# A change to a kernel

A Trainium2 kernel in raw Bass. Each change is traced through the code before it is run; then its result is given, and at the end why.

## The inputs

From the reference program:

~~~python
D_MODEL = 1024
BATCH = 1
SEQ = 512
DEPTH = 2
CHUNK = 64
N_META = 16
PAD_FRONT = 128 - N_META
Q_BLOCK = 128
NORM_EPS = 1e-6
NEG_INF = -1e30
A_HEADS = 8
A_DIM = 64
IDX_HEADS = 8
IDX_DIM = 64
IDX_SCALE = (IDX_DIM ** -0.5) * (IDX_HEADS ** -0.5)
TOPK_MAX = 256
B_HEADS = 4
B_DK = 64
B_DV = 128
GLA_GATE_RANK = 16
GLA_TAU = 16.0
C_HEADS = 4
C_DK = 64
C_DV = 128
ROPE_BASE = 10000.0
D_HEADS = 8
D_DIM = 64
REL_BUCKETS = 32
REL_MAX_DIST = 128
SPLIT_AB = (A_HEADS * A_DIM, A_HEADS * A_DIM, A_HEADS * A_DIM, A_HEADS * A_DIM,
            IDX_HEADS * IDX_DIM, IDX_DIM, IDX_HEADS,
            B_HEADS * B_DK, B_HEADS * B_DK, B_HEADS * B_DV, B_HEADS * B_DV, GLA_GATE_RANK)
SPLIT_CD = (C_HEADS * C_DK, C_HEADS * C_DK, C_HEADS * C_DV, C_HEADS * C_DV,
            D_HEADS * D_DIM, D_HEADS * D_DIM, D_HEADS * D_DIM, D_HEADS * D_DIM)
W_AB = sum(SPLIT_AB)
W_CD = sum(SPLIT_CD)
MIX_AB = A_HEADS * A_DIM + B_HEADS * B_DV
N_EVEN = (DEPTH + 1) // 2
def setup_inputs(seed=0):
    out = dict(first_inputs(seed))
    for name, value in second_inputs(seed + 1).items():
        if name != "x":
            out[name + "_2"] = value
    return out
def setup_inputs(seed=0):
    import zlib
    import numpy as np
    out = dict(_drawn_inputs(seed))
    spreads = {}
    factors = {'rel_bias': 6.849,
     'a_q_a_norm_2': 8.0,
     'a_kv_a_norm_2': 6.006,
     'a_q_head_norm_2': 8.0,
     'a_k_head_norm_2': 8.0,
     'ffn2_norm_2': 8.0,
     'a_pool_scale_2': 7.666}
    for name, (base, spread) in spreads.items():
        noise = np.random.default_rng([zlib.crc32(name.encode()), seed]).standard_normal(out[name].shape)
        drawn = base * np.exp(spread * noise) if base else spread * noise
        out[name] = __import__('jax').numpy.asarray(drawn.astype(out[name].dtype))
    for name, factor in factors.items():
        out[name] = (out[name] * factor).astype(out[name].dtype)
    return out
~~~

## The kernel

This version passes the check below. Parts that the changes do not touch are left out, as marked.

~~~python
import numpy as np
import concourse.bass as bass
from concourse import mybir
from contextlib import ExitStack
F32 = mybir.dt.float32
F32R = mybir.dt.float32r
BF16 = mybir.dt.bfloat16
ALU = mybir.AluOpType
ACT = mybir.ActivationFunctionType
AX = mybir.AxisListType
P = 128
D = 1024
KT = D // P
# ... lines 14 to 21 left out
BC = 256
# ... lines 23 to 36 left out
GROUPS = ((0, 8), (8, 8), (16, 6))
SEVEN_FROM = 4
QT, QN = KT // 2, SEQ // 2
LEFT = ("A11", "S1", "S2", "S4", "S3", "A12", "A22")
# ... lines 41 to 116 left out
def weight_plan():
    blocks, first = [], {}
    def add(name, weight, layer, row0, nrows, col0, ncols, evac, form="F", bank=None):
        first[name] = len(blocks)
        for c in range(col0, col0 + ncols, BC):
            w = min(BC, col0 + ncols - c)
            n = (NT + (form == "T1")) if form[0] == "T" else -(-w // P) * (1 + (form == "H"))
            j = n * ((c - col0) // BC)
# ... lines 125 to 152 left out
    def ffn(n, which, layer):
        first[f"ffn{n}"] = len(blocks)
        for t0, nt in GROUPS:
            for q in range(nt // 2):
                c = (t0 + 2 * q) * P
                if t0 + 2 * q >= SEVEN_FROM:
                    blocks.append(Block((f"ffn{which}_w_gate_2", layer), (0, D), [(c, BC, 0)], "DD", "S", [0, 0]))
                else:
                    blocks.append(Block((f"ffn{which}_w_gate_2", layer), (0, D), [(c, BC, 0)], "DD", "F", [0, 1]))
                blocks.append(Block((f"ffn{which}_w_up_2", layer), (0, D), [(c, BC, 0)], "DD", "F", [6, 7]))
            for q in range(D // BC):
                blocks.append(Block((f"ffn{which}_w_down_2", layer), (t0 * P, nt * P), [(q * BC, BC, 0)], "DD", "F",
                                    [4 + 2 * (q % 2), 5 + 2 * (q % 2)] if t0 != GROUPS[-1][0] else None))
# ... lines 166 to 176 left out
    for q in range(D // BC):
        for part, ev in ((1, "DD"), (2, "DD"), (0, "DD")):
            blocks.append(Block(("c_w_in_2", 0), (0, D), [(part * D + q * BC, BC, 0)], ev))
# ... lines 180 to 184 left out
    for b in blocks:
        b.unit0 = unit
        for i, e in enumerate(b.evac):
# ... lines 188 to 205 left out
LOW_BEFORE, HIGH_BEFORE, SEVENS = [0], [0], []
for _b, _blk in enumerate(BLOCKS):
    LOW_BEFORE.append(LOW_BEFORE[-1] + (len(LEFT) if _blk.form == "S" else -(-_blk.kts // 2)))
    HIGH_BEFORE.append(HIGH_BEFORE[-1] + (len(LEFT) if _blk.form == "S" else 1))
# ... lines 210 to 213 left out
def program(nc, inp, const_in, buckets_in, out, bias_line):
    ctx = ExitStack()
    sems = {}
    def S(name):
        if name not in sems:
            sems[name] = ctx.enter_context(nc.semaphore(name))
        return sems[name]
    ps = ctx.enter_context(nc.psum_tensor("ps", [P, 8, 512], F32))
# ... lines 222 to 225 left out
    raw = at("raw", 4224, [P, 2, KT, BC])
    wh = at("wh", 8320, [P, 2, KT, BC], F32R)
    wl = at("wl", 12416, [P, 2, KT, BC], F32R)
# ... lines 229 to 341 left out
    lat_squares = at("lat_squares", 51032, [P, 2, SEQ])
    qtT = at("qtT", XA, [P, HEADS, SEQ])
    qtok = at("qtok", XB, [P, NT, HEADS * MQK])
    sq = at("sq", 23808, [P, HEADS * MQK])
    qroot = at("qroot", 24832, [P, NT, HEADS])
    kroot = at("kroot", 24864, [P, NT, HEADS])
    mmx = at("mmx", 24896, [P, 2 + 2 * HEADS, 1])
    ropet = at("ropet", 28016, [P, 4, HEADS, ROPE // 2])
    ktT = at("ktT", 29744, [P, HEADS, SEQ])
    mlg = at("mlg", 33840, [P, 2, SEQ])
    mpt = at("mpt", 34864, [P, 4, SEQ])
    ksq = at("ksq", 34864, [P, NT, HEADS * HD])
    ktok = at("ktok", 36912, [P, 2, HEADS * MQK])
    mweighed = at("mweighed", 38448, [P, 512])
    mfactors = at("mfactors", 38960, [P, 512])
    krr = at("krr", 39472, [P, NT, ROPE])
    bf = at("bf", 34432, [P, KT, SEQ])
    thi = at("thi", 34432, [P, 4, QT, QN], F32R)
    tsum = at("tsum", 30336, [P, 4, QT, QN])
    tlo = at("tlo", 30336, [P, 4, QT, QN], F32R)
    swh = at("swh", 38528, [P, 3, QT, P], F32R)
    swl = at("swl", 40064, [P, 3, QT, P], F32R)
    ssum = at("ssum", 41600, [P, 4, QT, P])
    xs = at("xs", 43648, [P, 3, QN])
    gcb = at("gcb", 29744, [P, 2, SEQ])
    cu = at("cu", 30768, [P, 2, SEQ + 2])
    cy = at("cy", 31800, [P, 2, SEQ])
    rsq = at("rsq", 32824, [P, SEQ])
    xo = at("xo", 29744, [P, NT, D])
    xcols = slice(META, T)
    order = ["ab", "cd", "ffn0", "mla", "qlat", "kvlat", "ffn1", "ffn2", "conv", "ffn3"]
    LATE = ["ab", "cd", "ffn0", "mla", "ffn1", "ffn2", "conv", "ffn3"]
    LATE_GAIN = {"ab": ROW_AT["norm_g"], "cd": ROW_AT["norm_g"] + 8, "ffn0": NROWS, "mla": ROW_AT["mix_norm_2"], "ffn1": ROW_AT["ffn2_norm_2"],
                 "ffn2": ROW_AT["ffn1_norm_2"] + 8, "conv": ROW_AT["mix_norm_2"] + 8, "ffn3": ROW_AT["ffn2_norm_2"] + 8}
    mixh = lambda m: MH[:, m, :]
    mixl = lambda m: ML[:, m, :]
    mixparts = {"gla": lambda m: (MH[:, m:m + 4, :], ML[:, m:m + 4, :]), "dsa": lambda m: (MH[:, m:m + 4, :], ML[:, m:m + 4, :]),
                "ret": lambda m: (MHr, MLr),
                "mla": lambda m: (GH[:, m:m + 4, :], GL[:, m:m + 4, :])}
    tiles_before, roots_before = {}, {}
    tiles = roots = 0
    for i_, name in enumerate(order):
        tiles_before[name], roots_before[name] = (i_, tiles), roots
        tiles += {"qlat": 3, "kvlat": 2}.get(name, KT)
        roots += 2 if name == "ffn0" else 1
    def banks(b0, width, rows=P):
        return ps[0:rows, b0:b0 + 2, 0:width // 2]
    def halves(ap, width):
        return ap.rearrange("p (a b) -> p a b", a=2) if len(ap.shape) == 2 else ap
    RAWC = []
    c = [0, 0]
    for i_, blk in enumerate(BLOCKS):
        n_dma = len(blk.cols)
        c[i_ % 2] += 16 * n_dma
        RAWC.append(c[i_ % 2])
    def load_block(sp, b):
        blk = BLOCKS[b]
        if b >= 2:
            sp.wait_ge(S("weights_low"), LOW_BEFORE[b - 1])
        w = inp[blk.weight[0]][blk.weight[1]]
        r0, nr = blk.rows
        for c0, n, to in blk.cols:
            src = w[r0:r0 + nr, c0:c0 + n].rearrange("(k p) c -> p k c", p=P)
            sp.dma_start(raw[:, b % 2, 0:blk.kts, to:to + n], src).then_inc(S(f"raw_ready_{b % 2}"), 16)
    def blk_cols(b):
        blk = BLOCKS[b]
        c0, n, to = blk.cols[-1]
        return to + n
    def seven_raw(b, name):
        row, col = int(name[1]) - 1, int(name[2]) - 1
        return raw[:, b % 2, QT * col:QT * col + QT, P * row:P * row + P]
    def seven_full(b, name):
        return seven_raw(b, name) if name[0] == "A" else ssum[:, int(name[1]) - 1, :, :]
    def seven_left(b, name, tile, extra):
        if name[0] == "A":
            row, col = int(name[1]) - 1, int(name[2]) - 1
            return tile[:, b % 2, QT * col:QT * col + QT, P * row:P * row + P]
        return tile[:, b % 2, 0:QT, P:2 * P] if name == "S1" else extra[:, int(name[1]) - 2, :, :]
    def seven_right(name, plain, formed):
        if name[0] == "B":
# ... lines 422 to 452 stand in the diff
        u, n = BLOCKS[b].unit0, SEVENS.index(b)
        for j, (left, right) in enumerate(zip(LEFT, RIGHT)):
            pe.wait_ge(S("weights_low"), LOW_BEFORE[b] + j + 1)
            if left == "A11":
                wait_slot(pe, u)
            elif left in ("S2", "S4", "S3"):
                pe.wait_ge(S("gate_copy"), 3 * n + ("S2", "S4", "S3").index(left) + 1)
            elif left == "A22":
                pe.wait_ge(S("gate_mid"), n + 1)
            if first and right[0] == "T":
                pe.wait_ge(S("formed_low"), 4 * f + T_ORDER.index(right) + 1)
            o = ps[:, ACCUMULATOR[j], 0:QN]
            for k in range(QT):
                for x, (w, e, plain, formed) in enumerate(((wh, swh, NH2, thi), (wh, swh, NL2, tlo), (wl, swl, NH2, thi))):
                    last = nc.tensor.matmul(o, seven_left(b, left, w, e)[:, k, :], seven_right(right, plain, formed)[:, k, :],
                                            start=left in ("A11", "S1", "A12") and k == 0 and x == 0,
                                            stop=k == QT - 1 and x == 2, skip_group_check=True)
            if left in ("A12", "A22"):
                last.then_inc(S("unit_done"), 1)
            else:
                last.then_inc(S("gate_product"), 1)
    def seven_copy(act, b):
        n = SEVENS.index(b)
        for x, bank in enumerate((0, 1, 0)):
            act.wait_ge(S("gate_product"), 5 * n + x + 1)
            nc.scalar.activation(xs[:, x, :], ps[:, bank, 0:QN], ACT.Copy).then_inc(S("gate_copy"), 1)
    def seven_dve(dve, b, r):
        n, u = SEVENS.index(b), BLOCKS[b].unit0
        dve.wait_ge(S("gate_product"), 5 * n + 4)
        dve.wait_ge(S("gate_copy"), 3 * n + 3)
        step(dve, nc.vector.tensor_tensor(ps[:, 1, 0:QN], ps[:, 1, 0:QN], xs[:, 2, :], ALU.add))
        dve.wait_ge(S("gate_product"), 5 * n + 5)
        nc.vector.tensor_tensor(ps[:, 1, QN:SEQ], ps[:, 0, 0:QN], xs[:, 1, :], ALU.add).then_inc(S("gate_mid"), 1)
        dve.wait_ge(S("gate_mid"), n + 1)
        dve.wait_ge(S("unit_done"), u + 1)
        step(dve, nc.vector.tensor_tensor(ps[:, 2, 0:QN], ps[:, 2, 0:QN], xs[:, 0, :], ALU.add))
        nc.vector.tensor_tensor(sg[:, 0, 0:QN], ps[:, 2, 0:QN], r[:, 0:QN], ALU.mult)
        nc.vector.tensor_tensor(sg[:, 0, QN:SEQ], ps[:, 1, 0:QN], r[:, QN:SEQ], ALU.mult).then_inc(S("evac_dve"), 1)
        dve.wait_ge(S("unit_done"), u + 2)
        nc.vector.tensor_tensor(sg[:, 1, 0:QN], ps[:, 0, 0:QN], r[:, 0:QN], ALU.mult)
        nc.vector.tensor_tensor(sg[:, 1, QN:SEQ], ps[:, 1, QN:SEQ], r[:, QN:SEQ], ALU.mult).then_inc(S("evac_dve"), 1)
    def formed_base_act(act, f):
        g0 = LATE_GAIN[f"ffn{f}"]
        for m in range(KT):
            nc.scalar.activation(bf[:, m, :], H[:, m, META:T], ACT.Copy, scale=gain[:, g0 + m:g0 + m + 1]).then_inc(S("formed_base"), 1)
    def formed_sums_dve(dve, f, names):
        b = lambda row, col: bf[:, QT * row - QT:QT * row, QN * col - QN:QN * col]
        t = lambda name: tsum[:, T_ORDER.index(name), :, :]
        sums = {"T1": (b(1, 2), b(1, 1), 1), "T3": (b(2, 2), b(1, 2), 1), "T2": (b(2, 2), t("T1"), 1), "T4": (b(2, 1), t("T2"), 3)}
        dve.wait_ge(S("formed_base"), KT * f + KT)
        for name in names:
            p0, p1, after = sums[name]
            if name in ("T2", "T4"):
                dve.wait_ge(S("formed_sum"), 4 * f + after)
            nc.vector.tensor_tensor(t(name), p0, p1, ALU.subtract).then_inc(S("formed_sum"), 1)
    def formed_high_act(act, f):
        act.wait_ge(S("formed_sum"), 4 * f + 4)
        for j in range(4):
            nc.scalar.activation(thi[:, j, :, :], tsum[:, j, :, :], ACT.Copy).then_inc(S("formed_high"), 1)
    def formed_low_dve(dve, f):
        for j in range(4):
            dve.wait_ge(S("formed_high"), 4 * f + j + 1)
            nc.vector.tensor_tensor(tlo[:, j, :, :], tsum[:, j, :, :], thi[:, j, :, :].bitcast(F32), ALU.subtract).then_inc(S("formed_low"), 1)
    def split_high(act, b):
        if b >= len(BLOCKS):
            return
        if BLOCKS[b].form == "S":
            seven_high(act, b)
            return
        act.wait_ge(S(f"raw_ready_{b % 2}"), RAWC[b])
        if b >= 2:
            act.wait_ge(S("unit_done"), units_before(b - 1))
        k, w = BLOCKS[b].kts, blk_cols(b)
        nc.scalar.activation(wh[:, b % 2, 0:k, 0:w], raw[:, b % 2, 0:k, 0:w], ACT.Copy).then_inc(S("weights_high"), 1)
    def split_first_high(act, h):
        ks = slice(4 * h, 4 * h + 4)
        act.wait_ge(S("raw_ready_0" if h else "raw_first"), 16)
# ... lines 530 to 536 stand in the diff
            pool.wait_ge(S("weights_high"), HIGH_BEFORE[b + 1])
        k, w = BLOCKS[b].kts, blk_cols(b)
        for k0 in range(0, k, 2):
            if b == 0 and k0 % 4 == 0:
                pool.wait_ge(S("weights_high" if k0 else "first_high"), 1)
            ks = slice(k0, min(k, k0 + 2))
            nc.gpsimd.tensor_tensor(wl[:, b % 2, ks, 0:w], raw[:, b % 2, ks, 0:w], wh[:, b % 2, ks, 0:w].bitcast(F32), ALU.subtract).then_inc(S("weights_low"), 1)
    def wait_slot(pe, u):
        for v in UNITS[u][3]:
            e, n = UNITS[v][0:2]
            pe.wait_ge(S("evac_act" if e == "A" else "evac_dve"), n)
    def gemm_k(pe, b, i, k, hi, lo):
        blk = BLOCKS[b]
        s, total = b % 2, blk_cols(b)
        bank = bank_of(blk.unit0 + i)
        for n, (w, x) in enumerate(((wh, hi), (wh, lo), (wl, hi))):
            start, stop = k == 0 and n == 0, k == blk.kts - 1 and n == 2
            if blk.form == "W":
                m0, m1 = i * P, min(total, i * P + P)
                for h in range(2):
                    last = nc.tensor.matmul(ps[0:m1 - m0, bank + h, 0:T // 2], w[:, s, k, m0:m1],
                                            x(k)[:, h * (T // 2):(h + 1) * (T // 2)], start=start, stop=stop)
            elif blk.form == "H":
                m0, c0 = i // 2 * P, i % 2 * (T // 2)
                last = nc.tensor.matmul(ps[:, bank, 0:T // 2], w[:, s, k, m0:m0 + P], x(k)[:, c0:c0 + T // 2], start=start, stop=stop)
            elif blk.form == "F":
                m0, m1 = i * P, min(total, i * P + P)
                last = nc.tensor.matmul(ps[0:m1 - m0, bank, 0:SEQ], w[:, s, k, m0:m1], x(k), start=start, stop=stop)
            else:
                c0, n_tok = token_tile(i) if blk.form == "T1" else (i * P, P)
                last = nc.tensor.matmul(ps[0:n_tok, bank, 0:total], x(k)[:, c0:c0 + n_tok], w[:, s, k, 0:total], start=start, stop=stop)
        if k == blk.kts - 1:
            last.then_inc(S("unit_done"), 1)
    def gemm_halves(pe, b, hi, lo, ready):
        blk = BLOCKS[b]
        pe.wait_ge(S("weights_low"), LOW_BEFORE[b + 1])
        for i in range(2):
            wait_slot(pe, blk.unit0 + i)
        wide = blk.form == "W"
        w = T // 2 if wide else SEQ // 2
        for h in range(2):
            ready(pe, h)
            for i in range(2):
                bank = bank_of(blk.unit0 + i)
                o = ps[:, bank + h, 0:w] if wide else ps[:, bank, h * w:(h + 1) * w]
                for k in range(blk.kts):
                    for n, (weights, x) in enumerate(((wh, hi), (wh, lo), (wl, hi))):
                        last = nc.tensor.matmul(o, weights[:, b % 2, k, i * P:(i + 1) * P], x(k)[:, h * w:(h + 1) * w],
                                                start=k == 0 and n == 0, stop=k == blk.kts - 1 and n == 2)
                if h:
                    last.then_inc(S("unit_done"), 1)
    def unit_steps(pe, units, hi, lo):
        for b, i in units:
            wait_slot(pe, BLOCKS[b].unit0 + i)
            for k in range(BLOCKS[b].kts):
                if i == 0 and k % 2 == 0:
                    pe.wait_ge(S("weights_low"), low_count(b, k))
                gemm_k(pe, b, i, k, hi, lo)
                yield
    SUMS_AT = {"cd": (1, 3), "ffn0": (1, KT - 1)}
    def gemm(pe, b, hi, lo, ready=None, sums=None):
        blk = BLOCKS[b]
        for i in range(len(blk.evac)):
            wait_slot(pe, blk.unit0 + i)
            for k in range(blk.kts):
                if i == 0 and k % 2 == 0:
                    pe.wait_ge(S("weights_low"), low_count(b, k))
                if i == 0 and ready:
                    ready(k)
                gemm_k(pe, b, i, k, hi, lo)
                if sums and (i, k) == SUMS_AT.get(sums, (0, KT - 1)):
                    late_sum_pe(pe, sums)
    H_READY = {"cd": evacs_before(FIRST["out_dsa"], "D"), "ffn0": evacs_before(FIRST["out_sb"], "D"),
               "mla": evacs_before(FIRST["mla_in"], "D") - KT, "ffn1": evacs_before(FIRST["mla_out"], "D"),
               "ffn2": evacs_before(FIRST["ffn2"], "D") - KT, "conv": evacs_before(FIRST["conv_in"], "D") - KT,
               "ffn3": evacs_before(FIRST["conv_out"], "D")}
    def late_src(name, m):
        return H[:, m, :] if name in ("ab", "cd") else H[:, m, META:T]
    def late_pair(name, m):
        return (NH1[:, m, :], NL1[:, m, :]) if name in ("ab", "cd") else (NH2[:, m, :], NL2[:, m, :])
    def late_square_at(name, m):
        return tmp[:, m % 2, 0:T] if name in ("ab", "cd") else ps[:, 6 + m % 2, :]
    def late_high(act, name, m):
# ... lines 620 to 626 left out
        nc.scalar.activation(late_pair(name, m)[0], late_src(name, m), ACT.Copy, scale=g).then_inc(S("norm_high"), 1)
# ... lines 628 to 647 left out
    def late_low(dve, name, m):
# ... lines 649 to 651 left out
        nc.vector.scalar_tensor_tensor(out=lo, in0=late_src(name, m), scalar=g, in1=hi.bitcast(F32), op0=ALU.mult,
                                       op1=ALU.subtract).then_inc(S("norm_low"), 1)
# ... lines 654 to 719 left out
    def lat_act(act, m):
        n = tiles_before["qlat"][1] + m
        act.wait_ge(S("evac_dve"), UNITS[BLOCKS[FIRST["mla_in"]].unit0 + LAT_UNIT[m]][1])
        nc.scalar.activation(lath[:, m, :], lat_src(m), ACT.Copy, scale=lat_gain(m)).then_inc(S("norm_high"), 1)
# ... lines 724 to 726 left out
    def lat_dve(dve, m):
        n = tiles_before["qlat"][1] + m
        dve.wait_ge(S("norm_high"), n + 1)
        nc.vector.scalar_tensor_tensor(out=latl[:, m, :], in0=lat_src(m), scalar=lat_gain(m), in1=lath[:, m, :].bitcast(F32), op0=ALU.mult,
                                       op1=ALU.subtract).then_inc(S("norm_low"), 1)
# ... lines 732 to 784 left out
    def gate_low(dve, tag, i, tile0, tile, off=0):
# ... lines 786 to 790 left out
        nc.vector.tensor_tensor(lo[:, :, c0:c0 + n], t4, hi[:, :, c0:c0 + n].bitcast(F32), ALU.subtract).then_inc(S(tag + "_mix_low"), 1)
    def gate_act(act, tag, i, tile0, tile, off=0):
# ... lines 793 to 796 left out
        nc.scalar.activation(mixparts[tag](tile0)[0][:, :, c0:c0 + n], t4, ACT.Copy).then_inc(S(tag + "_mix_high"), 1)
# ... lines 798 to 831 left out
    def soft_pe(pe, A, ready):
# ... lines 833 to 864 left out
        def values(i):
# ... lines 866 to 875 left out
            for x, kt in enumerate(kts):
# ... lines 877 to 988 left out
    def soft_act(act, A, ready):
# ... lines 990 to 1003 left out
        def turned(i):
# ... lines 1005 to 1009 left out
            nc.scalar.activation(A.probs(i)[:, 0:t * P], ps[:, A.turn_at[i % len(A.turn_at)], 0:t * P], ACT.Copy).then_inc(S(tg + "_turned_out"), 1)
# ... lines 1011 to 1013 left out
                turned(i - 1)
            if A.between:
                A.between(act, i)
            if i % HEADS == 2 and i > 2:
                gate_act(act, tg, i // HEADS - 1, A.tile0, A.tiles[i // HEADS - 1], A.off)
        turned(N - 1)
        gate_act(act, tg, len(A.tiles) - 1, A.tile0, A.tiles[-1], A.off)
    AFTER = ("mla", "ffn2", "conv", None)
    def ffn_blocks(f):
        b = FIRST[f"ffn{f}"]
        for t0, nt in GROUPS:
            yield b, t0, nt // 2
            b += nt + D // BC
    def ffn_act(act, f):
        late_root_act(act, f"ffn{f}")
        formed_base_act(act, f)
        for b0, t0, pairs in ffn_blocks(f):
            if BLOCKS[b0].form == "S":
                seven_copy(act, b0)
            for p_ in range(pairs):
                u = BLOCKS[b0 + 2 * p_].unit0
                if BLOCKS[b0 + 2 * p_].form == "S":
                    split_high(act, b0 + 2 * p_ + 2)
                for i in range(2):
                    act.wait_ge(S("evac_dve"), UNITS[u + i][1])
                    nc.scalar.activation(sg[:, i, :], sg[:, i, :], ACT.Silu).then_inc(S("gate_silu"), 1)
                if BLOCKS[b0 + 2 * p_].form != "S":
                    split_high(act, b0 + 2 * p_ + 2)
                for i in range(2):
                    act.wait_ge(S("hidden"), FT * f + t0 + 2 * p_ + i + 1)
                    nc.scalar.activation(GH[:, 2 * p_ + i, :], tmp[:, i, 0:SEQ], ACT.Copy).then_inc(S("hidden_high"), 1)
                if p_ + 1 < pairs and BLOCKS[b0 + 2 * p_ + 2].form == "S":
                    seven_copy(act, b0 + 2 * p_ + 2)
                split_high(act, b0 + 2 * p_ + 3)
                if t0 + p_ == 0:
                    formed_high_act(act, f)
            for q in range(D // BC):
                if t0 == GROUPS[-1][0] and AFTER[f]:
                    late_pair_act(act, AFTER[f], q, b0 + 2 * pairs + q + 2)
                else:
                    split_high(act, b0 + 2 * pairs + q + 2)
    def ffn_dve(dve, f):
        late_scale_dve(dve, f"ffn{f}")
        r = both[:, :] if f == 0 else rstd[:, 0:SEQ]
        for b0, t0, pairs in ffn_blocks(f):
            for p_ in range(pairs):
                u = BLOCKS[b0 + 2 * p_].unit0
                done = FT * f + t0 + 2 * p_
                following = b0 + 2 * p_ + 2 if p_ + 1 < pairs and BLOCKS[b0 + 2 * p_ + 2].form == "S" else None
                if BLOCKS[b0 + 2 * p_].form == "S":
                    seven_dve(dve, b0 + 2 * p_, r)
                    if following:
                        seven_sums_dve(dve, following)
                else:
                    for i in range(2):
                        dve.wait_ge(S("unit_done"), u + i + 1)
                        nc.vector.tensor_tensor(sg[:, i, :], ps[:, bank_of(u + i), :], r, ALU.mult).then_inc(S("evac_dve"), 1)
                    if p_ == 0:
                        formed_sums_dve(dve, f, ("T1", "T3", "T2", "T4"))
                    else:
                        formed_low_dve(dve, f)
                    if following:
                        seven_sums_dve(dve, following)
                if f == 0 and t0 == 0 and p_ >= 2:
                    if p_ == 2:
                        dve.wait_ge(S("norm_root"), roots_before["ffn0"] + 2)
                        step(dve, nc.vector.reciprocal(rstd[:, 0:SEQ], rstd[:, 0:SEQ]))
                    for m in range(4 * (p_ - 2), 4 * (p_ - 2) + 4):
                        final_gain_dve(dve, m)
                for i in range(2):
                    dve.wait_ge(S("unit_done"), u + i + 3)
                    nc.vector.tensor_tensor(tmp[:, i, 0:SEQ], ps[:, bank_of(u + 2 + i), :], r, ALU.mult).then_inc(S("evac_dve"), 1)
                    dve.wait_ge(S("evac_dve"), UNITS[u + 2 + i][1])
                    dve.wait_ge(S("gate_silu"), 16 + done + i + 1)
                    nc.vector.tensor_tensor(tmp[:, i, 0:SEQ], sg[:, i, :], tmp[:, i, 0:SEQ], ALU.mult).then_inc(S("hidden"), 1)
                    dve.wait_ge(S("hidden_high"), done + i + 1)
                    nc.vector.tensor_tensor(GL[:, 2 * p_ + i, :], tmp[:, i, 0:SEQ], GH[:, 2 * p_ + i, :].bitcast(F32),
                                            ALU.subtract).then_inc(S("hidden_low"), 1)
            for m in range(KT):
                u = BLOCKS[b0 + 2 * pairs].unit0 + m
# ... lines 1094 to 1101 stand in the diff
                        late_add(dve, AFTER[f], m - 1)
            if t0 == GROUPS[-1][0] and AFTER[f]:
                late_add(dve, AFTER[f], KT - 1)
    def ffn_pe(pe, f):
        n2, l2, g2, gl2 = (lambda m: NH2[:, m, :]), (lambda m: NL2[:, m, :]), (lambda m: GH[:, m, :]), (lambda m: GL[:, m, :])
        for b0, t0, pairs in ffn_blocks(f):
            first = t0 == 0
            for j in range(2 * pairs):
                if BLOCKS[b0 + j].form == "S":
                    seven_pe(pe, b0 + j, f, first and t0 + j == SEVEN_FROM)
                    continue
                gemm(pe, b0 + j, n2, l2, late_ready(pe, f"ffn{f}") if first and j == 0 else None,
                     f"ffn{f}" if first and j == 0 else None)
            low0 = FT * f + t0
            for q in range(D // BC):
                gemm(pe, b0 + 2 * pairs + q, g2, gl2, (lambda k: pe.wait_ge(S("hidden_low"), low0 + k + 1)) if q == 0 else None)
    M_IN, Q_UP, KV_UP, P_OUT, M_OUT, F1 = (FIRST[n] for n in ("mla_in", "q_up", "kv_up", "out_pool", "mla_out", "ffn1"))
    C_IN, CV_OUT = FIRST["conv_in"], FIRST["conv_out"]
    def heads96(ap):
        return ap.rearrange("p (h e) -> p h e", h=HEADS)
    out_pool = [(P_OUT + q, i) for q in range(4) for i in range(2)]
    MLA_KSTEPS = [1] * 16 + [0] * 16
    MLA_ENDS = [3, 7, 11, 15]
    def out_pool_dve(dve, u):
        b, x = out_pool[u]
        dve.wait_ge(S("unit_done"), BLOCKS[b].unit0 + x + 1)
        nc.vector.tensor_tensor(H[:, u, META:T], ps[:, bank_of(BLOCKS[b].unit0 + x), :], H[:, u, META:T], ALU.add).then_inc(S("evac_dve"), 1)
    def mla_between(eng, i):
        if eng is act_e[0] and i == 2:
            split_high(eng, P_OUT + 3)
        if i - 1 in MLA_ENDS:
            u = 4 + MLA_ENDS.index(i - 1)
            if eng is dve_e[0]:
                out_pool_dve(eng, u)
            elif u % 2:
                split_high(act_e[0], out_pool[u][0] + 2)
    mla = Soft("mla", [1, 2, 3, 4], lambda h, c0, n: qtT[0:MQK, h, c0:c0 + n], lambda h, c0, n: ktT[0:MQK, h, c0:c0 + n],
               lambda kt, h: kvtok[:, kt - 1, h * P + HD:(h + 1) * P], lambda t: P * t, lambda t, n, h: qroot[0:n, t - 1, h:h + 1],
               lambda dve, i, t, h, n, w: const("causal", SEQ - P * t, w), META, mlg, mpt, mweighed, mfactors, mmx, None, 4, False, ((0, 1), (4, 6), None, (5, 7)),
               None, mla_between, one_bank=True, negated=True)
    def second_sp(sp):
        sp.wait_ge(S("unit_done"), units_before(FIRST["second"]))
        sp.dma_start(K[2][:, :], const_in[2]).then_inc(S("side_in"), 16)
        sp.dma_start(wpool[:, :, :], inp["a_w_pool_2"][0].rearrange("g c d -> c g d")).then_inc(S("side_in"), 16)
        for i, name in enumerate(("a_q_head_norm_2", "a_k_head_norm_2")):
            sp.dma_start(head_gain[:, i, :], inp[name][0:1, :].broadcast_to([P, MQK])).then_inc(S("side_in"), 16)
            sp.dma_start(gain_at_row[0:HD, i:i + 1], inp[name][0:1, 0:HD].rearrange("a d -> d a")).then_inc(S("side_in"), 16)
        for b in range(FIRST["second"] + 2, len(BLOCKS)):
            load_block(sp, b)
        for t in range(NT):
            sp.wait_ge(S("out_copied"), 2 * t + 2)
            sp.dma_start(out[0, t * P:(t + 1) * P, :], xo[:, t, :]).then_inc(S("out_stored"), 16)
        sp.wait_ge(S("out_stored"), 16 * NT)
    def second_pool(pool):
        for b in range(FIRST["second"], len(BLOCKS)):
            split_low(pool, b)
    def second_act(act):
        ffn_act(act, 0)
        late_root_act(act, "mla")
        lat_act(act, 0)
        lat_act(act, 1)
        split_high(act, M_IN + 2)
        lat_act(act, 2)
        split_high(act, M_IN + 3)
        lat_act(act, 3)
        lat_act(act, 4)
        split_high(act, M_IN + 4)
        split_high(act, M_IN + 5)
        lat_root_act(act)
        act.wait_ge(S("kr_turned"), 1)
        nc.scalar.activation(krt[:, :, :], ps[:, 5, 0:NT * ROPE].rearrange("p (t e) -> p t e", t=NT), ACT.Copy).then_inc(S("kr_out"), 1)
        split_high(act, M_IN + 6)
        act.wait_ge(S("parts_ready"), 3)
        def up_evict(b):
            for i in range(NT):
                u = BLOCKS[b].unit0 + i
                act.wait_ge(S("unit_done"), u + 1)
                if b >= Q_UP:
                    dst, r = qtok[:, i, (b - Q_UP) * BC:(b - Q_UP + 1) * BC], rl[:, i:i + 1]
                else:
                    dst, r = kvtok[:, i, (b - KV_UP) * BC:(b - KV_UP + 1) * BC], rl[:, NT + i:NT + i + 1]
                nc.scalar.activation(dst, ps[:, bank_of(u), 0:BC], ACT.Copy, scale=r).then_inc(S("evac_act"), 1)
# ... lines 1184 to 1189 left out
        def heads_out(n):
            dst, which, j = (ktT, 1, n) if n < NT else (qtT, 0, n - NT)
            act.wait_ge(S("head_turned"), 2 * n + 2)
            for g in range(2):
                nc.scalar.activation(dst[0:MQK, 4 * g:4 * g + 4, j * P:(j + 1) * P], ps[0:MQK, 4 + 2 * (n % 2) + g, :].rearrange("p (h c) -> p h c", h=4),
                                     ACT.Copy, scale=gain_at_row[:, which:which + 1]).then_inc(S("head_out"), 1)
        for g in range(4):
            up_evict(KV_UP + g)
        for g in range(4):
            act.wait_ge(S("pool_scaled"), g + 1)
            nc.scalar.activation(GH[:, g, :], tmp[:, g % 2, 0:SEQ], ACT.Copy).then_inc(S("pool_high"), 1)
# ... lines 1201 to 1232 left out
        for q in range(4):
            for j in range(3):
                b = C_IN + 3 * q + j
                if j == 2:
                    for i in range(2):
                        act.wait_ge(S("evac_dve"), UNITS[BLOCKS[b].unit0 + i][1])
                        nc.scalar.activation(GH[:, 2 * q + i, :], tmp[:, i, 0:SEQ], ACT.Copy).then_inc(S("conv_high"), 1)
# ... lines 1240 to 1242 left out
    def rope_tables_dve(dve):
# ... lines 1244 to 1248 left out
        for which, tab in ((0, qtab), (1, ktab)):
            for x, (name, g0) in enumerate((("mcos", HD), ("msin", HD + half), ("mcos", HD + half), ("msin", HD))):
# ... lines 1251 to 1253 left out
    def rope_dve(dve, x1, x2, o1, o2, tab, tmps):
# ... lines 1255 to 1258 left out
        nc.vector.tensor_tensor(o1, tmps[0], tmps[1], ALU.subtract)
# ... lines 1260 to 1292 left out
    def pool_dve(dve, g):
# ... lines 1294 to 1302 left out
        nc.vector.scalar_tensor_tensor(out=ut[:, g, :], in0=src, scalar=1.0 / (2 << g), in1=ut[:, g, :], op0=ALU.mult,
                                       op1=ALU.subtract).then_inc(S("pooled"), 1)
        dve.wait_ge(S("pooled"), g + 1)
    def pool_out_dve(dve):
        for g in range(4):
# ... lines 1308 to 1313 left out
            nc.vector.tensor_tensor(GL[:, g, :], tmp[:, g % 2, 0:SEQ], GH[:, g, :].bitcast(F32), ALU.subtract).then_inc(S("pool_low"), 1)
    def second_dve(dve):
# ... lines 1316 to 1318 left out
        def in_evict(x):
            u = BLOCKS[M_IN].unit0 + x
            n = ROPE if x == 3 else P
            dst = kr[:, :] if x == 3 else ut[:, x - 6, :] if x >= 6 else lat_src(LAT_UNIT.index(x))
            dve.wait_ge(S("unit_done"), u + 1)
            nc.vector.tensor_tensor(dst, ps[0:n, bank_of(u), :], rstd[0:n, 0:SEQ], ALU.mult).then_inc(S("evac_dve"), 1)
        for x in range(6):
            in_evict(x)
            if x in LAT_UNIT:
                lat_dve(dve, LAT_UNIT.index(x))
# ... lines 1329 to 1358 left out
        for q in range(4):
# ... lines 1360 to 1379 left out
            for i in range(2):
# ... lines 1381 to 1387 left out
                nc.vector.tensor_tensor(GL[:, m, :], tmp[:, i, 0:SEQ], GH[:, m, :].bitcast(F32), ALU.subtract).then_inc(S("conv_low"), 1)
# ... lines 1389 to 1481 left out
    def dsa_unit_ends():
        ends, done, x = [], 0, 0
        for i, n in enumerate(DSA_KSTEPS):
# ... lines 1485 to 1499 left out
    def dsa_evict_act(act, n):
# ... lines 1501 to 1506 left out
        elif x == 1:
            split_high(act, b + 2)
    LATE_ROUNDS = 6
    def dsa_between(eng, i):
        if eng is dve_e[0] and i <= LATE_ROUNDS:
            next(dsa.rounds, None)
        for n, end in enumerate(DSA_ENDS):
# ... lines 1514 to 1518 left out
            elif end == i - 1:
# ... lines 1520 to 1550 left out
    GLA_FILL = [[x for n, x in enumerate(aq + ak) if sum(GLA_KSTEPS[:i]) < 8 * (n + 1) <= sum(GLA_KSTEPS[:i + 1])] for i in range(len(GLA_KSTEPS))]
# ... lines 1552 to 1609 left out
    def index_dve(dve):
# ... lines 1611 to 1635 left out
        step(dve, nc.vector.tensor_tensor(e2[:, :, :], e2[:, :, :], e1[:, :, :], ALU.subtract))
# ... lines 1637 to 1640 left out
        for p_ in range(2):
            m = bc[:, p_, 0:META]
            nc.vector.tensor_tensor(e3[:, p_, 0:META], bc[:, p_, META - 1:META].broadcast_to([P, META]), m, ALU.subtract)
            b3 = bc[:, p_, META:T].rearrange("p (c i) -> p c i", i=CH)
            ins = nc.vector.tensor_tensor(e3[:, p_, META:T].rearrange("p (c i) -> p c i", i=CH),
                                          b3[:, :, CH - 1:CH].broadcast_to([P, 8, CH]), b3, ALU.subtract)
# ... lines 1647 to 1671 left out
    def ab_act(act, b, i):
# ... lines 1673 to 1675 left out
        if name == "iq":
            act.wait_ge(S("unit_done"), u + 1)
            nc.scalar.activation(iqT[:, m, :], ps[:, bank_of(u), :], ACT.Copy).then_inc(S("evac_act"), 1)
        elif name in ("av", "bv"):
# ... lines 1680 to 1684 left out
            dst = {"av": av, "bv": bv}[name][0:n, i, (b - FIRST[name]) * BC:(b - FIRST[name] + 1) * BC]
            nc.scalar.activation(dst, ps[0:n, bank_of(u), 0:BC], ACT.Copy, scale=rtok[0:n, i:i + 1]).then_inc(S("evac_act"), 1)
        elif name in ("ag", "bg"):
# ... lines 1688 to 1714 left out
    def cd_act(act, b, i):
        name = cd_name(b)
        u = BLOCKS[b].unit0 + i
        if name in ("cv", "dv0", "dv1"):
# ... lines 1719 to 1721 left out
            dst, c0 = {"cv": (cv, BC * (b - FIRST["cv"])), "dv0": (dv, 0), "dv1": (dv, BC)}[name]
            nc.scalar.activation(dst[0:n, i, c0:c0 + BC], ps[0:n, bank_of(u), 0:BC], ACT.Copy, scale=rtok[0:n, i:i + 1]).then_inc(S("evac_act"), 1)
        elif name in ("cg", "dg0", "dg1"):
# ... lines 1725 to 1729 left out
    def cd_dve(dve, b, i):
# ... lines 1731 to 1738 left out
        elif name in ("ck", "dk"):
# ... lines 1740 to 1766 left out
    def rotate_dve(dve, i):
# ... lines 1768 to 1772 left out
        t0 = tmp[:, 0, 0:w]
        if i < 2:
            ins = nc.vector.tensor_tensor(t0, ps[:, 4 + i, :], const("sin")[:, META:T], ALU.mult)
        else:
            ins = nc.vector.tensor_tensor(halves(t0, T), banks(6 - 2 * (i % 2), T), halves(const("sin"), T), ALU.mult)
# ... lines 1778 to 1780 left out
        nc.vector.tensor_tensor(x[:, p_, :], t0, tmp[:, 1, 0:w], ALU.add).then_inc(S("rotary_done"), 1)
# ... lines 1782 to 1819 left out
    def keys_act(act, L):
        for t in range(NT + 1):
            n = token_tile(t)[1]
            act.wait_ge(S(L.tag + "_keys_turned"), t + 1)
            if L.zeta:
                for h in range(LH):
                    z = const("zeta" if t else "zeta_meta", h, 1, n)
                    ins = nc.scalar.activation(L.kh[0:n, t, h * HD:(h + 1) * HD], ps[0:n, 4 + t % 4, h * HD:(h + 1) * HD], ACT.Copy, scale=z)
            else:
                ins = nc.scalar.activation(L.kh[0:n, t, :], ps[0:n, 4 + t % 4, 0:256], ACT.Copy)
# ... lines 1830 to 1948 left out
    def lin_act(act, L):
        tg = L.tag
        for i in range(L.first, NL_):
# ... lines 1952 to 1960 left out
            for h in range(2):
                hh = 2 * p_ + h
                ins = nc.scalar.activation(L.ob[0:n, t % 2, hh * P:(hh + 1) * P], ps[0:n, 3 + h, 0:P], ACT.Copy, accum_out=st[:, 0, hh:hh + 1])
# ... lines 1964 to 1985 left out
    def sb_pe(pe, steps):
# ... lines 1987 to 2010 left out
        def sums(f, between):
            for j in range(4):
# ... lines 2013 to 2027 left out
                elif part == 1:
# ... lines 2029 to 2062 left out
        for f in range(PHASES):
# ... lines 2064 to 2068 left out
            elif f == 1:
                pe.wait_ge(S("ret_gated"), NT)
            elif f % 2 == 0:
# ... lines 2072 to 2084 left out
    def sb_dve(dve):
# ... lines 2086 to 2098 left out
        def carry(f, part, h):
# ... lines 2100 to 2102 left out
            elif part == 1:
# ... lines 2104 to 2109 left out
        def low(n):
# ... lines 2111 to 2114 left out
            nc.vector.tensor_tensor(soft_lo[:, h, a:b], soft[:, h, a:b], soft_hi[:, h, a - P:b - P].bitcast(F32), ALU.subtract).then_inc(S("sb_soft_low"), 1)
        def gate(p):
# ... lines 2117 to 2120 left out
            nc.vector.tensor_tensor(MLs[:, p, 0:SEQ], tmp[:, p % 2, 0:SEQ], MHs[:, p, :].bitcast(F32), ALU.subtract).then_inc(S("sb_mix_low"), 1)
# ... lines 2122 to 2151 left out
    def sb_act(act):
# ... lines 2153 to 2169 left out
        def high_soft(n):
# ... lines 2171 to 2173 left out
            nc.scalar.activation(soft_hi[:, h, a - P:b - P], soft_of(n), ACT.Copy).then_inc(S("sb_soft_high"), 1)
        def high(p):
            act.wait_ge(S("sb_gated"), p + 1)
            nc.scalar.activation(MHs[:, p, :], tmp[:, p % 2, 0:SEQ], ACT.Copy).then_inc(S("sb_mix_high"), 1)
# ... lines 2178 to 2204 left out
    def out_tail_dve(dve, b0, wide, after):
        for m in range(KT):
            u = BLOCKS[b0].unit0 + m
# ... lines 2208 to 2220 left out
    def out_tail_act(act, b0, after):
        for q in range(KT // 2):
            late_pair_act(act, after, q, b0 + q + 2)
    block = ctx.enter_context(nc.Block())
    @block.sync
    def _(sp):
# ... lines 2227 to 2232 left out
        for h in range(2):
            src = inp["w_in_ab"][0][h * D // 2:(h + 1) * D // 2, BLOCKS[0].cols[0][0]:BLOCKS[0].cols[0][0] + BC].rearrange("(k p) c -> p k c", p=P)
# ... lines 2235 to 2256 left out
    def _(pool):
        for b in range(OG + 1):
            split_low(pool, b)
        for i in range(HEADS, 5 * HEADS):
# ... lines 2261 to 2272 left out
            if i in (9, 15, 23, 31):
                split_low(pool, OG + 1 + (9, 15, 23, 31).index(i))
# ... lines 2275 to 2278 left out
    def _(act):
# ... lines 2280 to 2289 left out
        for t in range(NT - 1):
            act.wait_ge(S("turned_in"), 2 * t + 3)
            nc.scalar.activation(H[:, 4:8, META + t * P:META + (t + 1) * P], ps[:, 4 + (2 * t + 2) % 4, :].rearrange("p (k n) -> p k n", k=4),
                                 ACT.Copy).then_inc(S("h_done_act"), 1)
# ... lines 2294 to 2304 left out
        nc.scalar.activation(line[:, 0:512], ps[0:HEADS, 5, :], ACT.Copy).then_inc(S("bias_rows"), 1)
        nc.scalar.activation(line[:, 512:BIAS_SPAN], ps[0:HEADS, 6, 0:BIAS_SPAN - 512], ACT.Copy).then_inc(S("bias_rows"), 1)
# ... lines 2307 to 2340 left out
    def _(dve):
# ... lines 2342 to 2367 left out
        for n, _ in enumerate(topk_steps(dve, (0, 1))):
# ... lines 2369 to 2404 left out
    def _(pe):
# ... lines 2406 to 2479 left out
        for b in range(C0, FIRST["dq0"]):
# ... lines 2481 to 2483 left out
            elif b == FIRST["cg"]:
# ... lines 2485 to 2490 left out
            elif b == FIRST["dk"] + 1:
# ... lines 2492 to 2526 left out
~~~

## The check

Each version is built for the chip and then run in the instruction-level simulator with its race detector on. The run must end, and the outputs must be finite and agree with the reference within bounds. A version can fail by a data race, a semaphore race, a deadlock, NaN or inf, wrong values, a read of memory that it has not written, or a refusal by the build. The simulator fills memory that was never written with NaN and refuses most reads of bytes that still belong to an earlier tile.

## Change 1, to the kernel above

~~~diff
--- before.py
+++ after.py
@@ -422,31 +422,31 @@
             row, col = int(name[1]) - 1, int(name[2]) - 1
             return plain[:, QT * row:QT * row + QT, QN * col:QN * col + QN]
         return formed[:, T_ORDER.index(name), :, :]
-    def seven_sums_pool(pool, b):
-        pool.wait_ge(S(f"raw_ready_{b % 2}"), RAWC[b])
-        nc.gpsimd.tensor_tensor(ssum[:, 2, :, :], seven_raw(b, "A11"), seven_raw(b, "A21"), ALU.subtract).then_inc(S("gate_sum"), 1)
-        nc.gpsimd.tensor_tensor(ssum[:, 0, :, :], seven_raw(b, "A21"), seven_raw(b, "A22"), ALU.add).then_inc(S("gate_sum"), 1)
     def seven_sums_dve(dve, b):
         n = SEVENS.index(b)
-        dve.wait_ge(S("gate_sum"), 2 * n + 1)
-        nc.vector.tensor_tensor(ssum[:, 1, :, :], seven_raw(b, "A22"), ssum[:, 2, :, :], ALU.subtract).then_inc(S("gate_mix"), 1)
-        dve.wait_ge(S("gate_mix"), 2 * n + 1)
-        nc.vector.tensor_tensor(ssum[:, 3, :, :], seven_raw(b, "A12"), ssum[:, 1, :, :], ALU.subtract).then_inc(S("gate_mix"), 1)
+        a21 = ps[:, 3, :].rearrange("p (k c) -> p k c", k=QT)
+        dve.wait_ge(S(f"raw_ready_{b % 2}"), RAWC[b])
+        dve.wait_ge(S("gate_side"), n + 1)
+        nc.vector.tensor_tensor(ssum[:, 0, :, :], a21, seven_raw(b, "A22"), ALU.add).then_inc(S("gate_sum"), 1)
+        nc.vector.tensor_tensor(ssum[:, 2, :, :], seven_raw(b, "A11"), a21, ALU.subtract).then_inc(S("gate_sum"), 1)
+        dve.wait_ge(S("gate_sum"), 4 * n + 2)
+        nc.vector.tensor_tensor(ssum[:, 1, :, :], seven_raw(b, "A22"), ssum[:, 2, :, :], ALU.subtract).then_inc(S("gate_sum"), 1)
+        dve.wait_ge(S("gate_sum"), 4 * n + 3)
+        nc.vector.tensor_tensor(ssum[:, 3, :, :], seven_raw(b, "A12"), ssum[:, 1, :, :], ALU.subtract).then_inc(S("gate_sum"), 1)
     def seven_high(act, b):
         n = SEVENS.index(b)
         act.wait_ge(S(f"raw_ready_{b % 2}"), RAWC[b])
+        if n:
+            act.wait_ge(S("gate_sum"), 4 * n)
         act.wait_ge(S("unit_done"), units_before(b - 1))
-        for name in LEFT:
-            if name == "S1":
-                act.wait_ge(S("gate_sum"), 2 * n + 2)
-            elif name == "S2":
-                act.wait_ge(S("gate_mix"), 2 * n + 1)
-            elif name == "S4":
-                act.wait_ge(S("gate_mix"), 2 * n + 2)
+        nc.scalar.activation(ps[:, 3, :].rearrange("p (k c) -> p k c", k=QT), seven_raw(b, "A21"), ACT.Copy).then_inc(S("gate_side"), 1)
+        for name in ("A11", "A12", "A22", "S1", "S3", "S2", "S4"):
+            if name[0] == "S":
+                act.wait_ge(S("gate_sum"), 4 * n + ("S1", "S3", "S2", "S4").index(name) + 1)
             nc.scalar.activation(seven_left(b, name, wh, swh), seven_full(b, name), ACT.Copy).then_inc(S("weights_high"), 1)
     def seven_low(pool, b):
-        for j, name in enumerate(LEFT):
-            pool.wait_ge(S("weights_high"), HIGH_BEFORE[b] + j + 1)
+        for name in LEFT:
+            pool.wait_ge(S("weights_high"), HIGH_BEFORE[b] + ("A11", "A12", "A22", "S1", "S3", "S2", "S4").index(name) + 1)
             nc.gpsimd.tensor_tensor(seven_left(b, name, wl, swl), seven_full(b, name), seven_left(b, name, wh, swh).bitcast(F32),
                                     ALU.subtract).then_inc(S("weights_low"), 1)
     def seven_pe(pe, b, f, first):
@@ -530,7 +530,6 @@
         nc.scalar.activation(wh[:, 0, ks, :], raw[:, 0, ks, :], ACT.Copy).then_inc(S("weights_high" if h else "first_high"), 1)
     def split_low(pool, b):
         if BLOCKS[b].form == "S":
-            seven_sums_pool(pool, b)
             seven_low(pool, b)
             return
         if b:
@@ -1094,8 +1093,8 @@
                 dve.wait_ge(S("unit_done"), u + 1)
                 nc.vector.scalar_tensor_tensor(out=H[:, m, META:T], in0=ps[:, bank_of(u), :], scalar=0.5, in1=H[:, m, META:T],
                                                op0=ALU.mult, op1=ALU.add).then_inc(S("evac_dve"), 1)
-                if m == 5 and t0 != GROUPS[-1][0]:
-                    seven_sums_dve(dve, b0 + 2 * pairs + D // BC)
+            if t0 != GROUPS[-1][0]:
+                seven_sums_dve(dve, b0 + 2 * pairs + D // BC)
                 if t0 == GROUPS[-1][0] and AFTER[f]:
                     late_low(dve, AFTER[f], m)
                     if m:
~~~

### Trace

1. The diff in order.
   - `seven_sums_pool` is removed. It wrote `ssum[2]` and `ssum[0]` on GpSimd.
   - `seven_sums_dve` now forms all four `ssum` slots. It reads A21 from PSUM bank 3, waits `raw_ready` and `gate_side`, and counts on `gate_sum`, four per block. `gate_mix` disappears.
   - `seven_high` gains a wait `gate_sum >= 4n`, an ACT copy of A21 into bank 3 with `gate_side`, and a new order A11, A12, A22, S1, S3, S2, S4.
   - `seven_low` keeps LEFT order but looks up its `weights_high` index in the new order.
   - `split_low` loses the call to `seven_sums_pool`.
   - In `ffn_dve`, the `if m == 5 and ...` call inside the `m` loop is replaced by a call under `if t0 != GROUPS[-1][0]:`, indented one level less.

2. Values. S3 = A11 - A21 goes to slot 2, S1 = A21 + A22 to slot 0, S2 = A22 - slot 2 to slot 1, and S4 = A12 - slot 1 to slot 3. These equal the old formulas. The shape of `a21` is `[P, 4, 128]`, 512 fp32, one whole bank, and `seven_raw` gives `[P, QT=4, P]`. Each DVE instruction has at most one PSUM input. ACT writes fp32 to PSUM, which the engine may do. Operands are legal.

3. Semaphore `gate_sum`. Only DVE increments it. For n=0, S1 gives 1 and S3 gives 2, then the wait for `4*0+2` lets S2 read slot 2. S2 gives 3 and the wait for 3 lets S4 read slot 1, giving 4. ACT waits 1, 2, 3, 4 for S1, S3, S2, S4, matching the tuple's index. For n=1 the values are 5 to 8. Closed.

4. Does Pool take each high part after it exists? New positions are A11 1, A12 2, A22 3, S1 4, S3 5, S2 6, S4 7. LEFT is A11, S1, S2, S4, S3, A12, A22, so Pool waits 1, 4, 6, 7, 5, 2, 3 above `HIGH_BEFORE[b]`. `weights_high` comes from ACT in queue order. PE counts `weights_low` in LEFT order, as before. Closed.

5. Can bank 3 be overwritten while DVE reads it? ACT waits `gate_sum >= 4n` before the copy, so for n=1 all four earlier sums are complete. PE use of bank 3: the printed FFN banks are 0,1 for plain gates, 6,7 for ups, and 4 to 7 for downs outside the last group. The DVE combination of seven-product blocks reads only banks 0, 1 and 2. `ACCUMULATOR` itself is left out. The copy also waits `unit_done >= units_before(b - 1)`, which covers block b-2. No conflict shows.

6. Can DVE overwrite `ssum` while ACT or Pool still reads the previous block's sums? The following sums are issued after `seven_dve(b)`, which waits `unit_done >= u + 2`. PE reached A22 only after `weights_low >= LOW_BEFORE[b] + 7`, so Pool had finished, and ACT before it. Across a group boundary the down units come later still. Ordered.

7. `raw` reuse: `load_block(b)` waits for `weights_low` of block b-2. Pool's S4 follows ACT's S4, which follows DVE's fourth sum. All DVE reads of `raw` precede it, and the A21 copy precedes the sums by `gate_side`. Closed.

8. Does the new chain deadlock at a pair? With p_=1 of group 0, ACT finishes silu and enters `seven_high(b0+4)`, copies A21, then waits for S1. DVE has evacuated the gate and run `formed_low_dve`, whose `formed_high` came at p_=0, then issues the sums. It proceeds. In a seven pair, ACT enters the next `seven_high` before silu. Its copy needs the current block's units, and DVE's `seven_dve` needs `gate_copy`, which ACT did earlier in `seven_copy`. It proceeds.

9. Group boundary: ACT at q=2 enters `seven_high` of the next group's first block, and waits for sums that now come after m=7. Units m=6,7 belong to down block q=3, whose high split ACT did at q=1. PE needs no further ACT work for it, so DVE reaches m=7 and then the sums. No cycle.

10. Nesting of the last hunk. After the change the code reads
    `            if t0 != GROUPS[-1][0]:`
    `                seven_sums_dve(dve, b0 + 2 * pairs + D // BC)`
    `                if t0 == GROUPS[-1][0] and AFTER[f]:`
    `                    late_low(dve, AFTER[f], m)`
    The `if` at 12 spaces ends the `for m in range(KT)` loop. The unchanged `if t0 == ...` at 16 spaces is now inside the new `if`. Is this body reachable? For t0=0 and t0=8 the inner test is false; for t0=16 the outer test is false. The body never runs.

11. What goes with it, at f=0, t0=16, AFTER "mla"? Before, m=0..7 issued eight `late_low`, each writing an NL2 tile and `.then_inc(S("norm_low"), 1)`, and `late_add` for tiles 0 to 6. Now only `late_add(dve, "mla", 7)` remains. ACT still runs `late_pair_act` for every q, so `norm_high` goes on.

12. Could another instruction supply `norm_low`? `lat_dve` does, but in `second_dve` it comes after `in_evict`, which waits `unit_done >= BLOCKS[M_IN].unit0 + x + 1`. PE must first multiply the mla input by the low parts in NL2. The PE's `late_ready` is left out, but PE reads NL2 tiles written only by `late_low`, and the passing kernel must order that read, with `norm_low` the counter on the write. With `tiles_before["mla"]` = 24, the full count is 32 and the counter stays at 24. PE waits for mla_in, and ACT waits for `evac_dve` in `lat_act(0)`. The missing seven `late_add` steps would starve the sum and root chain too, whose lines are left out.

13. Forecast. The new bank 3 path and the sums close. The certain fault is the swallowed body of step 10, met on every schedule at the end of ffn0: the low-part counter never rises and the queues stand still. A race or stale values would need the unseen waits to be absent, or the one remaining `late_add` to pass without its own ordering; both are less likely. A hang is expected.

Verdict before the run: it deadlocks (chance of passing: 2 in 100).

### Result

The version deadlocked.

~~~text
DeadlockException: Deadlock detected!
simulate(): machine quiescent with 20 timeline(s) still parked — deadlock:
  core 0 I-1187: parked on SemWait { wait: SyncWait { sync_type: semaphore, id: 118, ant_name: Some("weights_high"), wait_mode: sem_ge_imm, wait_value: Some(136), wait_reg: None }, receive_overhead_ns: 35 }
  core 0 I-16554: parked on SemWait { wait: SyncWait { sync_type: semaphore, id: 110, ant_name: Some("weights_low"), wait_mode: sem_ge_imm, wait_value: Some(316), wait_reg: None }, receive_overhead_ns: 12 }
  core 0 I-3639: parked on SemWait { wait: SyncWait { sync_type: semaphore, id: 130, ant_name: Some("square_added"), wait_mode: sem_ge_imm, wait_value: Some(25), wait_reg: None }, receive_overhead_ns: 8 }
[cut]
~~~

## Trying a fix

Steps 10 and 11 found this fault. The wait for `square_added` 25 fits tile 0 of "mla", 24 tiles standing before it; the waits for `weights_high` 136 and `weights_low` 316 likely follow. The message is cut. The late steps must return to the `m` loop, the sums after it.

~~~diff
--- before.py
+++ after.py
@@ -1094,10 +1094,10 @@
                 nc.vector.scalar_tensor_tensor(out=H[:, m, META:T], in0=ps[:, bank_of(u), :], scalar=0.5, in1=H[:, m, META:T],
                                                op0=ALU.mult, op1=ALU.add).then_inc(S("evac_dve"), 1)
-            if t0 != GROUPS[-1][0]:
-                seven_sums_dve(dve, b0 + 2 * pairs + D // BC)
                 if t0 == GROUPS[-1][0] and AFTER[f]:
                     late_low(dve, AFTER[f], m)
                     if m:
                         late_add(dve, AFTER[f], m - 1)
+            if t0 != GROUPS[-1][0]:
+                seven_sums_dve(dve, b0 + 2 * pairs + D // BC)
             if t0 == GROUPS[-1][0] and AFTER[f]:
                 late_add(dve, AFTER[f], KT - 1)
~~~

Each last group again issues eight `late_low` and eight `late_add` calls, so both counts rise as in the passing kernel. The sums still follow m=7 of the first two groups, whose down blocks need no work that waits for them. The remaining risk is a use of bank 3 in a left-out line, or a fault after ffn0 that the hang hid. The printed waits order the copy and the sums, so a pass is likely. Chance of passing: 88 in 100.

The patched version passed the check.

The run confirms that putting the late steps back in the `m` loop ends the deadlock; the patched version was not run on a chip. The patch cures the fault and keeps the bank 3 path and the sums after the loop. The forecast's "Each last group" is too wide: `AFTER` ends in `None`, so ffn3 issues no late calls. The reading of `square_added` 25 rests on left-out lines.

## Why change 1 failed

The rule is Python's nesting, read from the code: a line at 12 spaces ends the body at 16, and an `if` at 16 below it belongs to the new `if`. Before the change the call stood inside the loop under `if m == 5`, a sibling of the late steps. The Trainium skill's page on debugging hangs lists unsatisfiable semaphore waits as a cause of hangs, so a chip would hang too (not run).

The trace in hindsight. The forecast was right. Step 10 decided it by reading the nesting and showing the body unreachable. Step 11 says ACT "still runs `late_pair_act` for every q, so `norm_high` goes on"; the message makes it likely that ScalarE stops at mla tile 2 instead, waiting for the add of tile 0, because squares alternate between two places. Step 12 says "ACT waits for `evac_dve` in `lat_act(0)`"; ScalarE likely never gets that far, and the part of the message that is shown names no `norm_low`. Its remark that missing `late_add` steps starve the sum chain is nearer the message. Steps 11 and 12 rested on left-out helper lines. The pass of the patched version supports steps 3 to 9, the bank 3 path and the `gate_sum` order, in the simulator only.

To carry over. When a diff changes the indentation of an `if` inside a loop, read the unchanged lines below it under the new nesting and check for each group whether they still run, then look for waits on the semaphores they raised.
